# A change to a kernel

A Trainium2 kernel in raw Bass. Each change is traced through the code before it is run; then its result is given, and at the end why.

## The inputs

From the reference program:

~~~python
D_MODEL = 1024
BATCH = 1
SEQ = 128
DEPTH = 4
DEC_BATCH = 1
DEC_SEQ = 512
PAST_LEN = 128
GRID_W = 64
N_MIXERS = 3
N_LAYERS_A = (DEPTH + 2) // 3
N_LAYERS_B = (DEPTH + 1) // 3
N_LAYERS_C = DEPTH // 3
N_MOD = 6
D_FF = 4 * D_MODEL
DEEPNORM_ALPHA = (2.0 * DEPTH) ** 0.25
DEEPNORM_BETA = (8.0 * DEPTH) ** -0.25
LN_EPS = 1e-5
RW_HEAD = 64
RW_HEADS = D_MODEL // RW_HEAD
RW_DECAY_RANK = 64
RW_ICL_RANK = 64
RW_GATE_RANK = 128
RW_GN_EPS = 64e-5
AT_HEAD = 64
AT_HEADS = D_MODEL // AT_HEAD
AT_KV_HEADS = AT_HEADS // 4
Q_BLOCK = 128
ROPE_THETA = 10000.0
DN_HEADS = 8
DN_HEAD_K = D_MODEL // DN_HEADS
DN_HEAD_V = D_MODEL // DN_HEADS
DN_CONV = 3
DN_CHUNK = 64
kernel_name = 'hybrid_dit_rwkv7_gqa_gdn_step'
~~~

The reference program's inputs, by name, type and shape:

~~~text
x_prompt: float32 [1, 128, 1024]
x_sample: float32 [1, 512, 1024]
state_rwkv: float32 [1, 2, 2, 16, 64, 64]
cache_k: float32 [1, 1, 128, 4, 64]
cache_v: float32 [1, 1, 128, 4, 64]
state_delta: float32 [1, 1, 2, 8, 128, 128]
c: float32 [1, 1024]
c_ctx: float32 [1024]
w_mod: float32 [4, 1024, 6144]
b_mod: float32 [4, 6144]
ln_g: float32 [4, 2, 1024]
ln_b: float32 [4, 2, 1024]
w_fc1: float32 [4, 1024, 4096]
w_fc2: float32 [4, 4096, 1024]
rw_mu: float32 [2, 6, 1024]
rw_wrkv: float32 [2, 3, 1024, 1024]
rw_w0: float32 [2, 2, 1024]
rw_w1: float32 [2, 2, 1024, 64]
rw_w2: float32 [2, 2, 64, 1024]
rw_a0: float32 [2, 2, 1024]
rw_a1: float32 [2, 2, 1024, 64]
rw_a2: float32 [2, 2, 64, 1024]
rw_g1: float32 [2, 1024, 128]
rw_g2: float32 [2, 128, 1024]
rw_kk: float32 [2, 1024]
rw_ka: float32 [2, 1024]
rw_rk: float32 [2, 16, 64]
rw_gn_g: float32 [2, 1024]
rw_gn_b: float32 [2, 1024]
rw_wo: float32 [2, 1024, 1024]
at_wqkv: float32 [1, 1024, 1536]
at_qn: float32 [1, 64]
at_kn: float32 [1, 64]
at_wo: float32 [1, 1024, 1024]
dn_win: float32 [1, 1024, 4128]
dn_conv: float32 [1, 3, 3072]
dn_alog: float32 [1, 2, 8]
dn_dtb: float32 [1, 2, 8]
dn_ng: float32 [1, 128]
dn_wo: float32 [1, 1024, 1024]
~~~

## The kernel

This version passes the check below. Parts that the changes do not touch are left out, as marked.

~~~python
from contextlib import ExitStack, contextmanager
import concourse.bass as bass
import numpy as np
from concourse import mybir
F32 = mybir.dt.float32
F32R = mybir.dt.float32r
I32 = mybir.dt.int32
ACT = mybir.ActivationFunctionType
ALU = mybir.AluOpType
AX = mybir.AxisListType
P = 128
D = 1024
DEPTH = 4
NB = D // P
LAT, CTX = 512, 128
T = LAT + CTX
# ... lines 17 to 24 left out
HALF_DECAY = float(np.exp(-0.5))
RW_LAYERS = 2
RW_HEADS, DN_HEADS = 16, 8
AT_HEADS, AT_KV, HD = 16, 4, 64
HW = T + 4
H_LAT = slice(1, 1 + LAT)
H_CTX = slice(2 + LAT, 2 + LAT + CTX)
S_LAT = slice(0, LAT)
S_CTX = slice(LAT, T)
TT = 2 * T
NCHUNK = T // C
NLAT = LAT // C
GROUP = 4
NGROUP = NCHUNK // 2
LEVELS = 5
K_ID, K_BO, K_ONE = 0, 128, 256
# ... lines 41 to 51 left out
    same = r[:, None] // C == r[None, :] // C
# ... lines 53 to 62 left out
        at = K_LV + n * P
# ... lines 64 to 90 left out
        key, _, n = name.partition(":")
# ... lines 92 to 98 left out
def buffers(nc):
    with ExitStack() as stack:
        count = [0]
        def sb(name, *shape, dt=F32):
            return stack.enter_context(nc.sbuf_tensor(unique(name), [P, *shape], dt))
        def banks(n):
            return [stack.enter_context(nc.psum_tensor(unique(f"bank{b}"), [P, 512], F32)) for b in range(n)]
        yield sb, banks
# ... lines 107 to 112 left out
def start(nc, g):
    with phase(nc, "loaded", "sig") as s, nc.Block() as block:
        @block.sync
        def _(sp):
            sp.dma_start(g.x[:, :, :], blocks(g.d["x_t"])).then_inc(s["loaded"], 16)
            sp.dma_start(g.const[:, :], g.d["consts"]).then_inc(s["loaded"], 16)
# ... lines 119 to 143 left out
def modulation(nc, g, n_slabs):
    slabs = list(range(n_slabs))
    with buffers(nc) as (sb, banks), phase(
# ... lines 147 to 149 left out
        bank = banks(4)
        with nc.Block() as block:
            @block.sync
            def _(sp):
                sp.dma_start(sel[:, :], g.d["mod_sel"]).then_inc(s["sel_loaded"], 16)
                for n, slab_n in enumerate(slabs):
# ... lines 156 to 160 left out
            def _(pe):
                def columns_of(n):
# ... lines 163 to 165 left out
                    for m in range(MOD_BLOCKS):
                        last = nc.tensor.matmul(bank[2 + n % 2][:, 2 * m:2 * m + 2], rows[:, n % 2, m * P:(m + 1) * P], sel[:, :],
# ... lines 168 to 171 left out
                for n in range(len(slabs)):
# ... lines 173 to 175 left out
                    for k in range(NB):
                        kr = slice(32 * (k % 4), 32 * (k % 4) + 32)
                        last = nc.tensor.matmul(bank[n % 2][kr, :], silu32[:, k, :], ring[:, n % MOD_RING, k, :], start=(k < 4),
# ... lines 179 to 184 left out
            def _(act):
                for n in range(len(slabs)):
# ... lines 187 to 189 left out
                    nc.scalar.copy(rows[:, n % 2, :], bank[n % 2][:, :]).then_inc(s["rows_ready"], 1)
            @block.vector
            def _(dve):
# ... lines 193 to 195 left out
                for n, slab_n in enumerate(slabs):
                    dve.wait_ge(s["cols_ready"], n + 1)
                    here = slice(slab_n * MOD_BLOCKS, (slab_n + 1) * MOD_BLOCKS)
                    for c in range(2):
                        last = nc.vector.tensor_tensor(g.mods[:, here, c:c + 1].rearrange("p n o -> p (n o)"),
                                                       bank[2 + n % 2][:, c:2 * MOD_BLOCKS:2], g.bmod[:, here], ALU.add)
# ... lines 202 to 204 left out
def modulate_blocks(dve, nc, g, ready, scale, shift, done=None):
    for b in range(NB):
        ready(b)
        for c, (hs, xs) in enumerate(((H_LAT, S_LAT), (H_CTX, S_CTX))):
            last = nc.vector.tensor_scalar(g.h[:, b, hs], g.x[:, b, xs], g.mods[:, scale + b, c:c + 1],
# ... lines 210 to 218 left out
HALF = T // 2
UNITS = 4
class Splitter:
# ... lines 222 to 237 left out
    def product(self, acc, n, m, k, x_hi, x_lo, first, end):
        parts = ((self.hi, x_hi), (self.hi, x_lo), (self.lo, x_hi))
        for q, (wt, x) in enumerate(parts):
# ... lines 241 to 244 left out
def token_parts(buf, b):
    return ((buf[:, b, H_LAT], S_LAT), (buf[:, b, H_CTX], S_CTX))
def projection(nc, g, w, n_pairs, out=None, keep=None, mix=None, load=None):
    PER = 2
    n_pass = n_pairs // PER
    names = SPLIT_SEMS + ["stored:4", "mixed", f"src_loaded:{NB}"]
    with buffers(nc) as (sb, banks), phase(nc, *names) as s:
# ... lines 252 to 255 left out
        bank = banks(8)
        acc = [(bank[2 * u], bank[2 * u + 1]) for u in range(UNITS)]
        def source(b):
            if mix is not None:
                return token_parts(src, b % 2)
            return ((src[:, b, :], slice(0, T)),) if load is not None else token_parts(g.h, b)
        with nc.Block() as block:
# ... lines 263 to 290 left out
            def _(act):
                act.sem_inc(s["evacuated"], UNITS)
                for b in range(NB):
# ... lines 294 to 297 left out
                    for ap, cols in source(b):
                        last = nc.scalar.copy(x_hi[:, b, cols], ap)
# ... lines 300 to 302 left out
                if keep is None:
                    for u in range(UNITS):
                        act.sem_inc(s["stored"][u], 16)
                def block_(i, more):
                    for n in range(PER):
                        if n < PER - 1 or more:
                            ring.upper(act, i, PER, n + 1)
                        for m in range(2):
                            u = 2 * n + m
                            act.wait_ge(s["mm_done"], at(i, UNITS, u + 5))
                            if keep is None:
                                act.wait_ge(s["stored"][u], at(i, 16, 16))
# ... lines 315 to 320 left out
                            if keep is None:
                                act.wait_ge(s["evacuated"], at(i, UNITS, u + 5))
                                act.dma_start(slab(out, i * UNITS + u), stage[:, u, :]).then_inc(s["stored"][u], 16)
# ... lines 324 to 326 left out
                if keep is None:
                    for u in range(UNITS):
                        act.wait_ge(s["stored"][u], 16 * (n_pass + 1))
            @block.vector
            def _(dve):
                def lower(b):
                    dve.wait_ge(s["hi_ready"], b + 1)
                    for ap, cols in source(b):
                        last = nc.vector.tensor_tensor(x_lo[:, b, cols], ap, x_hi[:, b, cols].bitcast(F32), ALU.subtract)
# ... lines 336 to 358 left out
def mlp(nc, g, w, delta):
    QUARTERS, PER = NFB // NB, 8
    names = SPLIT_SEMS + ["cleared", "added", "link", "hidden"]
    PASS_UNITS = 2 * PER
    with buffers(nc) as (sb, banks), phase(nc, *names) as s:
# ... lines 364 to 367 left out
        bank = banks(8)
        acc = [(bank[2 * u], bank[2 * u + 1]) for u in range(UNITS)]
        with nc.Block() as block:
# ... lines 371 to 393 left out
            def _(act):
                act.sem_inc(s["evacuated"], UNITS)
                for b in range(NB):
                    for ap, cols in token_parts(g.h, b):
                        last = nc.scalar.copy(x_hi[:, b, cols], ap)
# ... lines 399 to 401 left out
                def block_(i, more):
                    for n in range(PER):
                        if n < PER - 1 or more:
                            ring.upper(act, i, PER, n + 1)
                        for m in range(2):
                            u = 2 * n + m
                            act.wait_ge(s["mm_done"], at(i, PASS_UNITS, u + 5))
                            row_used = s["added"] if u < 2 or u >= NB + 2 else s["hidden"]
# ... lines 410 to 416 left out
                block_(QUARTERS - 1, False)
            @block.vector
            def _(dve):
                dve.sem_inc(s["wl_ready"], 2)
                dve.sem_inc(s["added"], NB)
                for b in range(NB):
                    dve.wait_ge(s["hi_ready"], b + 1)
                    for ap, cols in token_parts(g.h, b):
                        last = nc.vector.tensor_tensor(x_lo[:, b, cols], ap, x_hi[:, b, cols].bitcast(F32), ALU.subtract)
                    last.then_inc(s["src_ready"], 1)
                    if b == 3:
                        ring.rest(dve, 0, PER, 0)
                nc.vector.memset(delta[:, :, :], 0.0).then_inc(s["cleared"], 1)
                dve.wait_ge(s["cleared"], 1)
                def block_(i, more):
                    link = Link(dve, s["link"], i, 2 * NB)
                    for n in range(PER):
                        if n < PER - 1 or more:
                            ring.rest(dve, i, PER, n + 1)
                        for m in range(2):
                            u = 2 * n + m
                            row = stage[:, u % 2, :]
                            dve.wait_ge(s["evacuated"], at(i, PASS_UNITS, u + 5))
                            if u < NB:
                                link(nc.vector.tensor_tensor(row, row, row, ALU.mult))
                                link(nc.vector.tensor_copy(y_hi[:, u, :], row))
                                nc.vector.tensor_tensor(y_lo[:, u, :], row, y_hi[:, u, :].bitcast(F32),
                                                        ALU.subtract).then_inc(s["hidden"], 1)
                            else:
                                nc.vector.tensor_tensor(delta[:, u - NB, :], delta[:, u - NB, :], row,
                                                        ALU.add).then_inc(s["added"], 1)
                    link.end()
                with dve.Fori(0, QUARTERS - 1) as i:
# ... lines 450 to 465 stand in the diff
            @block.sync
            def _(sp):
                if nxt is None:
                    for b in range(NB):
                        sp.wait_ge(s["gained"], b + 1)
                        sp.dma_start(g.d["y_out"][b], g.x[:, b, :]).then_inc(s["stored"], 16)
                    sp.wait_ge(s["stored"], 16 * NB)
            @block.gpsimd
            def _(pool):
                if not first:
                    nc.gpsimd.tensor_scalar(past[:, :], g.vec[:, col - NG:col], ALPHA, None, ALU.mult).then_inc(s["past_cols"], 1)
                if nxt is not None:
                    scale, shift = (g.mods[:, at_:at_ + NB, :] for at_ in nxt)
                    wide = lambda ap: ap.unsqueeze(2).to_broadcast([P, NB, 2])
                    nc.gpsimd.tensor_tensor(mul[:, :, :], scale, wide(gain), ALU.mult).then_inc(s["next_cols"], 1)
                    nc.gpsimd.tensor_tensor(add[:, :, :], scale, wide(bias), ALU.mult).then_inc(s["next_cols"], 1)
                    pool.wait_ge(s["next_cols"], 2)
                    nc.gpsimd.tensor_tensor(add[:, :, :], add[:, :, :], shift, ALU.add).then_inc(s["next_cols"], 1)
            @block.scalar
            def _(act):
# ... lines 486 to 504 stand in the diff
                    act.wait_ge(s["scaled"], b + 1)
                    if nxt is None:
                        nc.scalar.activation(g.x[:, b, :], g.x[:, b, :], ACT.Identity, scale=gain[:, b:b + 1],
                                             bias=bias[:, b:b + 1]).then_inc(s["gained"], 1)
                    else:
                        for c, (hs, xs) in enumerate(((H_LAT, S_LAT), (H_CTX, S_CTX))):
                            nc.scalar.activation(g.h[:, b, hs], g.x[:, b, xs], ACT.Identity, scale=mul[:, b, c:c + 1],
                                                 bias=add[:, b, c:c + 1])
            @block.tensor
# ... lines 514 to 529 stand in the diff
                    dve.wait_ge(s["gated"], b + 1)
                    nc.vector.scalar_tensor_tensor(g.x[:, b, :], g.x[:, b, :], ALPHA if first else past[:, b:b + 1], dl[:, b, :],
# ... lines 532 to 543 stand in the diff
    yield buf[:, :, 0, :], chunked(plain)
    yield buf[:, 0:NLAT, 1, :], chunked(plain[:, S_LAT][:, ::-1])
    yield buf[:, NLAT:NCHUNK, 1, :], chunked(plain[:, S_CTX][:, ::-1])
def unit(u, hh):
    return GROUP * (u // 2) + 2 * hh + u % 2
def flat4(ap):
    return ap.rearrange("p u n -> p (u n)")
INVERSE_SEMS = ["first_t", "first_n_ps", "xx_ready", "y_ps", "ly_ready", "x_ps", "inv_ready"]
PER_GROUP = dict(first_t=2, first_n_ps=2, xx_ready=2 + 2 * (LEVELS - 1), y_ps=2 * LEVELS, ly_ready=2 * LEVELS,
                 x_ps=2 * LEVELS, inv_ready=2)
def group_at(i, j, name, k):
    return at(i, PER_GROUP[name] * NGROUP, PER_GROUP[name] * j + k)
def invert_first_pe(pe, nc, g, s, w, i, j, h):
    pe.wait_ge(s["first_t"], group_at(i, j, "first_t", h + 1))
    for n in range(2):
        last = nc.tensor.transpose(w.y_bank[h][:, (2 + n) * P:(3 + n) * P], w.x0[h][:, 1, n, :], g.ident)
    last.then_inc(s["first_n_ps"], 1)
def invert_pe(pe, nc, g, s, w, i, j, more, between):
    for lv in range(LEVELS):
        xx = [w.xx[:, h] if lv else w.x0[h] for h in range(2)]
        for h in range(2):
            pe.wait_ge(s["xx_ready"], group_at(i, j, "xx_ready", 2 * lv + h + 1))
            if lv == LEVELS - 1 and more:
                invert_first_pe(pe, nc, g, s, w, i, j + 1, h)
            for n in range(2):
                last = nc.tensor.matmul(w.y_bank[h][:, n * P:(n + 1) * P], w.lt[:, j % 2, 2 * h + n, :], xx[h][:, 0, n, :],
                                        start=True, stop=True)
            last.then_inc(s["y_ps"], 1)
        for h in range(2):
            pe.wait_ge(s["ly_ready"], group_at(i, j, "ly_ready", 2 * lv + h + 1))
            if lv == 0 and j:
                pe.wait_ge(s["inv_ready"], group_at(i, j - 1, "inv_ready", h + 1))
            for n in range(2):
                last = nc.tensor.matmul(w.x_bank[h][:, (2 + n) * P:(3 + n) * P], w.y[:, h, n, :], xx[h][:, 1, n, :],
# ... lines 578 to 624 left out
def token_shift(nc, g):
    with phase(nc, "neighbours") as s, nc.Block() as block:
        @block.vector
        def _(dve):
            nc.vector.memset(g.xx[:, :, :], 0.0).then_inc(s["neighbours"], 1)
            for edge in (slice(0, 1), slice(H_LAT.stop, H_CTX.start), slice(H_CTX.stop, HW)):
# ... lines 631 to 639 left out
def low_rank(nc, g, j, low):
    with buffers(nc) as (sb, banks), phase(nc, "loaded", "mixed", "mm_done", "evacuated") as s:
        wt = sb("low_w", 3, NB, P)
        xi = sb("low_x", 2, NB, HW)
        bank = banks(4)
        with nc.Block() as block:
# ... lines 646 to 650 left out
            def _(dve):
                for n, m in enumerate((1, 4, 5)):
# ... lines 653 to 660 left out
            def _(pe):
                pe.wait_ge(s["loaded"], 16)
                for n in range(3):
# ... lines 664 to 666 left out
                    for k in range(NB):
                        nc.tensor.matmul(bank[2 * (n % 2)][:, :], wt[:, n, k, :], xi[:, n % 2, k, H_LAT],
                                         start=(k == 0), stop=(k == NB - 1))
                        last = nc.tensor.matmul(bank[2 * (n % 2) + 1][:, 0:CTX], wt[:, n, k, :], xi[:, n % 2, k, H_CTX],
# ... lines 671 to 673 left out
            def _(act):
                for n, fn in enumerate((ACT.Tanh, ACT.Copy, ACT.Sigmoid)):
                    act.wait_ge(s["mm_done"], n + 1)
                    nc.scalar.activation(low[:, n, S_LAT], bank[2 * (n % 2)][:, :], fn)
                    nc.scalar.activation(low[:, n, S_CTX], bank[2 * (n % 2) + 1][:, 0:CTX], fn).then_inc(s["evacuated"], 1)
# ... lines 679 to 706 left out
        at = TB_LVI + n * C
# ... lines 708 to 727 left out
def steps_at(e, s, n=None):
    first = s * 2 * C if e else LAT if s == 0 else (s - 1) * 2 * C
    return slice(first, first + 2 * C) if n is None else slice(first + n * C, first + (n + 1) * C)
def both_ways(plain):
    return (plain, plain[:, ::-1])
def rwkv_heads(nc, g, j, low, first_slab, MODS):
# ... lines 734 to 742 left out
    with buffers(nc) as (sb, banks), phase(nc, *names) as s:
# ... lines 744 to 765 left out
        prod_bank, (y_bank, x_bank, xt_bank, c_bank, o_bank, m_bank) = (lambda b: (b[0:2], b[2:8]))(banks(8))
        i64 = table[:, TB_I64:TB_I64 + C]
        rows = [slice(0, C), slice(C, P)]
        col = lambda i, n: hcols[:, i, n:n + 1]
        four = lambda bank: bank[:, 0:4 * C]
        flat = lambda ap: ap.rearrange("p u c -> p (u c)")
        decay_at = lambda e, first: eb[:, e, :, first:first + C]
        halves = (slice(0, HALF), slice(HALF, T))
        blocks_at = (slice(0, 3 * P), slice(3 * P, T))
# ... lines 775 to 786 left out
        with nc.Block() as block:
# ... lines 788 to 837 left out
            def _(pool):
# ... lines 839 to 846 left out
                def root(out, sums, tmp, wide, done, n):
                    neg, sqr = tmp[:, 0, :], tmp[:, 1, :]
                    link = Link(pool, done, n, ROOT_LINKS)
                    link(nc.gpsimd.tensor_scalar(neg, sums[:, :], -0.5, None, ALU.mult))
# ... lines 851 to 857 left out
                def prologue(i, q):
                    p = i % 2
                    if q == 1:
                        pool.wait_ge(s["k_guess"], 2 * i + 2)
                        root(nkr, nk, newton_k, wide, s["k_root"], i)
                    for e, when in enumerate((3, 5)):
# ... lines 864 to 866 left out
                    for e, when in enumerate((7, 9)):
# ... lines 868 to 888 left out
                for t, level, c, q in positions():
# ... lines 890 to 902 left out
                    if 1 <= c and q == Q_VSUM:
                        pool.wait_ge(s["v_guess"], 2 * c)
                        root(nvr, nv, newton_v, wide, s["v_root"], c - 1)
            @block.scalar
            def _(act):
                def square(i):
                    act.wait_ge(s["rk_loaded"], 32 * (i + 1))
                    nc.scalar.activation(sq[:, :], rk[:, 1, :], ACT.Square, scale=col(i, W_KK)).then_inc(s["squared"], 1)
                def prologue(i, c, q):
                    p = i % 2
                    if q == Q_KSUM:
# ... lines 914 to 916 left out
                        nc.scalar.activation(nk[:, :], m_bank[:, 0:10], ACT.Identity, bias=g.eps_nrm).then_inc(s["m_free"], 1)
                    for e in range(2):
                        for h in range(2):
                            if q == Q_RATE[2 * e + h]:
# ... lines 921 to 923 left out
                                out = both_ways(ld[:, e, :])[e][:, halves[h]]
                                nc.scalar.activation(out, m_bank[:, 0:HALF], ACT.Tanh, bias=half[:, i, e:e + 1],
                                                     scale=0.5).then_inc(s["m_free"], 1)
                            if q == Q_ICL[2 * e + h]:
                                act.wait_ge(s["m_ps"], turn[c, q] + 1)
                                out = both_ways(bk[:, p, 0, e, :])[e][:, halves[h]]
                                nc.scalar.activation(out, m_bank[:, 0:HALF], ACT.Tanh, bias=half[:, i, 2 + e:3 + e],
                                                     scale=0.5).then_inc(s["m_free"], 1)
                    for e, (when_in, when_inv, when_key) in enumerate(((6, 7, 9), (8, 9, 12))):
                        if q == when_in:
# ... lines 934 to 938 left out
                            nc.scalar.activation(decay_at(e, 1), chunked(gc[:, e, :]), ACT.Exp,
                                                 scale=-0.5 * HALF_DECAY).then_inc(s["decay_in"], 1)
                        if q == when_inv:
                            nc.scalar.activation(gc[:, e, :], gc[:, e, :], ACT.Exp,
                                                 scale=0.5 * HALF_DECAY).then_inc(s["decay_inv"], 1)
                        if q == when_key:
                            act.wait_ge(s["m_free"], turn[c, Q_ICL[2 * e + 1]] + 1)
                            nc.scalar.activation(bk[:, p, 1, e, :], bk[:, p, 0, e, :], ACT.Identity, bias=ka2[:, i, 1:2],
                                                 scale=ka2[:, i, 0:1]).then_inc(s["key_gain"], 1)
                    for h in range(2):
                        if q == Q_GATE[h]:
# ... lines 950 to 952 left out
                            nc.scalar.copy(gate[:, p, halves[h]], m_bank[:, 0:HALF]).then_inc(s["m_free"], 1)
                def epilogue(i, c, q):
                    for h in range(2):
                        if q == Q_CENTRE[h]:
# ... lines 957 to 960 left out
                            nc.scalar.copy(cent[:, halves[h]], m_bank[:, 0:HALF]).then_inc(s["m_free"], 1)
                    if q == Q_VSUM:
# ... lines 963 to 965 left out
                        nc.scalar.activation(nv[:, :], m_bank[:, 0:10], ACT.Identity, bias=g.eps_gn,
                                             scale=1.0 / C).then_inc(s["m_free"], 1)
# ... lines 968 to 1010 left out
            def _(pe):
                pe.wait_ge(s["coefs"], 6)
                pe.wait_ge(s["cols_loaded"], 32)
                def products(n, m):
# ... lines 1015 to 1023 left out
                    for e in range(2):
                        at_ = steps_at(e, sg, m)
                        for left in range(2):
                            for hr in rows:
                                c0 = (2 * e + left) * P
# ... lines 1029 to 1031 left out
                def tokens(n, m):
# ... lines 1033 to 1035 left out
                    for e in range(2):
                        at_ = steps_at(e, sg, m)
                        v = vv[:, p, e, :]
                        for q, src in enumerate((bk[:, p, 1, e, :], v, bk[:, p, 0, e, :])):
                            for hr in rows:
                                c0 = (3 * e + q) * C
# ... lines 1042 to 1152 left out
                def spread(wide, h):
# ... lines 1154 to 1157 left out
                def prologue(i, c, q):
# ... lines 1159 to 1172 left out
                    for h in range(2):
                        if q == Q_KNORM[h]:
                            pe.wait_ge(s["m_free"], turn[c, q])
                            pe.wait_ge(s["k_root"], ROOT_LINKS * (i + 1))
                            spread(wide, h).then_inc(s["m_ps"], 1)
# ... lines 1178 to 1186 left out
                def epilogue(i, c, q):
                    for h in range(2):
# ... lines 1189 to 1193 left out
                        if q == Q_VNORM[h]:
                            pe.wait_ge(s["m_free"], turn[c, q])
                            pe.wait_ge(s["v_root"], ROOT_LINKS * (i + 1))
                            spread(wide, h).then_inc(s["m_ps"], 1)
# ... lines 1198 to 1412 left out
def normed_rotated(nc, g):
    NQK = 10
    names = ["passed", "const", "loaded:2", "squares", "sums", "root", "normed", "swapped", "link", "link_first", "done", "stored:2", "cache"]
    with buffers(nc) as (sb, banks), phase(nc, *names) as s:
# ... lines 1417 to 1419 left out
        bank = banks(8)
        ss = [(bank[2 * b], bank[2 * b + 1]) for b in range(2)]
        sw = [(bank[4 + 2 * b], bank[5 + 2 * b]) for b in range(2)]
        with nc.Block() as block:
            @block.sync
            def _(sp):
                sp.dma_start(tab[:, :, :], g.d["rope_t"]).then_inc(s["const"], 16)
                sp.dma_start(perm[:, :], g.d["rope_perm"]).then_inc(s["const"], 16)
# ... lines 1428 to 1430 left out
                def store(n, b):
                    sp.dma_start(slab(g.d["qk_rot"], n), out[:, b, :]).then_inc(s["stored"][b], 16)
                for b in range(2):
                    sp.sem_inc(s["stored"][b], 16)
# ... lines 1435 to 1443 left out
                for b in range(2):
                    sp.wait_ge(s["stored"][b], 16 * (NQK // 2 + 1))
                for b in range(2):
                    sp.dma_start(g.d["kv_out"][b], g.d["qk_rot"][8 + b, :, S_CTX]).then_inc(s["cache"], 16)
                    sp.dma_start(g.d["kv_out"][2 + b], g.d["qkv"][10 + b, :, S_CTX]).then_inc(s["cache"], 16)
                sp.wait_ge(s["cache"], 64)
            @block.scalar
            def _(act):
                with act.Fori(0, NQK // 2) as i:
                    for b in range(2):
                        act.wait_ge(s["loaded"][b], at(i, 32, 32))
                        nc.scalar.activation(sq[:, b, :], qb[:, b, :], ACT.Square).then_inc(s["squares"], 1)
                        act.wait_ge(s["sums"], at(i, 2, b + 1))
                        lat, ctx = ss[b]
                        nc.scalar.activation(rn[:, b, S_LAT], lat[:, :], ACT.Sqrt, bias=g.eps_nrm, scale=1.0 / HD)
                        nc.scalar.activation(rn[:, b, S_CTX], ctx[:, 0:CTX], ACT.Sqrt, bias=g.eps_nrm,
                                             scale=1.0 / HD).then_inc(s["root"], 1)
            @block.tensor
            def _(pe):
                def sums(i, b):
                    pe.wait_ge(s["squares"], at(i, 2, b + 1))
                    lat, ctx = ss[b % 2]
                    nc.tensor.matmul(lat[:, :], g.mask(K_BO), sq[:, b % 2, S_LAT], start=True, stop=True)
                    nc.tensor.matmul(ctx[:, 0:CTX], g.mask(K_BO), sq[:, b % 2, S_CTX], start=True, stop=True).then_inc(s["sums"], 1)
                def pair(i, more):
                    for b in range(2):
# ... lines 1470 to 1474 left out
                        nc.tensor.matmul(ctx[:, 0:CTX], perm[:, :], qb[:, b, S_CTX], start=True, stop=True).then_inc(s["swapped"], 1)
                pe.wait_ge(s["const"], 32)
# ... lines 1477 to 1481 left out
            def _(dve):
                dve.wait_ge(s["const"], 32)
                with dve.Fori(0, NQK // 2) as i:
                    link = Link(dve, s["link"], i, 6)
                    for b in range(2):
                        dve.wait_ge(s["root"], at(i, 2, b + 1))
# ... lines 1488 to 1491 left out
                        dve.wait_ge(s["stored"][b], at(i, 16, 16))
# ... lines 1493 to 1498 left out
def attention_heads(nc, g):
# ... lines 1500 to 1503 left out
    with buffers(nc) as (sb, banks), phase(nc, *names) as s:
# ... lines 1505 to 1509 left out
        with ExitStack() as stack:
# ... lines 1511 to 1518 left out
            with nc.Block() as block:
                @block.sync
                def _(sp):
                    sp.sem_inc(s["stored"], 16)
                    with sp.Fori(0, AT_KV) as i:
                        wait_alone(sp, s["stored"], at(i, 16, 16), s["passed"])
# ... lines 1525 to 1531 left out
                        sp.dma_start(g.d["mixed_heads"][bass.ds(i * GROUPS, GROUPS)].rearrange("h c t -> c h t"),
                                     o4[0:HD, :, :]).then_inc(s["stored"], 16)
                    sp.wait_ge(s["stored"], 16 * (AT_KV + 1))
                @block.tensor
                def _(pe):
                    def scores(i, n):
                        h, q = tiles[n]
                        cols, _ = keys_of(q)
# ... lines 1540 to 1547 left out
                        else:
                            nc.tensor.matmul(out[:, 0, 0:P], qs, kt[0:HD, cols], start=True, stop=True).then_inc(s["scores"], 1)
# ... lines 1550 to 1580 left out
                def _(act):
                    with act.Fori(0, AT_KV) as i:
# ... lines 1583 to 1592 left out
                        for n, (h, q) in enumerate(tiles):
# ... lines 1594 to 1597 left out
                            nc.scalar.activation(pb[:, n % 2, 0:width], flat(sc[n % 2])[:, 0:width], ACT.Exp, scale=SCALE,
                                                 bias=mx[:, n:n + 1], accum_out=rsum[:, n:n + 1]).then_inc(s["exps"], 1)
# ... lines 1600 to 1632 left out
C_END = 4 * NCHUNK
N_COLS = 10
def delta_gates(nc, g):
# ... lines 1636 to 1638 left out
    with buffers(nc) as (sb, banks), phase(nc, *names) as s:
# ... lines 1640 to 1644 left out
        cols = sb("cols", DN_HEADS, C_END)
        rate = sb("rate", 2)
        bank = banks(4)
        pairs = lambda r0: rows[H8, r0:r0 + TT].rearrange("p (u e c) -> p u e c", u=NCHUNK, e=2)
        with nc.Block() as block:
            @block.sync
            def _(sp):
# ... lines 1652 to 1659 left out
                for h in range(DN_HEADS):
                    sp.dma_start(g.d["dn_cols"][h], cols[:, h, :]).then_inc(s["stored"], 16)
                sp.dma_start(g.d["dn_rows"], rows[H8, :]).then_inc(s["stored"], 16)
                sp.wait_ge(s["stored"], 16 * (DN_HEADS + 1))
            @block.tensor
            def _(pe):
# ... lines 1666 to 1671 left out
                pe.wait_ge(s["scaled"], 4)
# ... lines 1673 to 1680 left out
            def _(act):
                act.wait_ge(s["mm_done"], 1)
                nc.scalar.copy(raw[0:4 * DN_HEADS, S_LAT], bank[0][0:4 * DN_HEADS, :])
                nc.scalar.copy(raw[0:4 * DN_HEADS, S_CTX], bank[1][0:4 * DN_HEADS, 0:CTX]).then_inc(s["out"], 1)
                act.wait_ge(s["rate"], 1)
                nc.scalar.activation(tmp[H8, :, :], tmp[H8, :, :], ACT.Exp, scale=-1.0).then_inc(s["exps"], 1)
                nc.scalar.activation(rate[H8, :], small[H8, 0:2], ACT.Exp).then_inc(s["exps"], 1)
                act.wait_ge(s["exps"], 1)
                nc.scalar.activation(tmp[H8, :, :], tmp[H8, :, :], ACT.Ln, bias=g.const[H8, K_ONE:K_ONE + 1]).then_inc(s["exps"], 1)
                nc.scalar.activation(ab[H8, 1, :, :], ab[H8, 1, :, :], ACT.Sigmoid).then_inc(s["exps"], 1)
                act.wait_ge(s["sums"], 1)
                nc.scalar.activation(rows[H8, R_EG:R_EG + TT], rows[H8, R_G:R_G + TT], ACT.Exp).then_inc(s["decays"], 1)
                nc.scalar.activation(rows[H8, R_EL:R_END].rearrange("p (u e) -> p u e", e=2), pairs(R_G)[:, :, :, C - 1],
                                     ACT.Exp).then_inc(s["decays"], 1)
                act.wait_ge(s["sums"], 2)
                nc.scalar.activation(ed[H8, :], ed[H8, :], ACT.Exp).then_inc(s["scaled"], 1)
                for n in range(4):
                    act.wait_ge(s["cols_ps"], n + 1)
                    nc.scalar.copy(cols[:, :, n * NCHUNK:(n + 1) * NCHUNK].rearrange("p h u -> p u h"),
                                   bank[2 + n % 2][:, 0:NCHUNK * DN_HEADS].rearrange("p (u h) -> p u h", h=DN_HEADS)).then_inc(s["cols_out"], 2)
            @block.vector
            def _(dve):
# ... lines 1703 to 1721 left out
                nc.vector.tensor_tensor_scan(rows[H8, R_G:R_G + TT], g.const[H8, K_SCAN:K_SCAN + TT], nb[H8, :], 0.0,
                                             ALU.mult, ALU.add).then_inc(s["sums"], 1)
                dve.wait_ge(s["sums"], 1)
                nc.vector.tensor_tensor(ed[H8, :].rearrange("p (n c) -> p n c", c=C),
                                        rows[H8, R_G:R_G + TT].rearrange("p (n c) -> p n c", c=C)[:, :, C - 1:C]
                                        .to_broadcast([DN_HEADS, 2 * NCHUNK, C]),
                                        rows[H8, R_G:R_G + TT].rearrange("p (n c) -> p n c", c=C), ALU.subtract).then_inc(s["sums"], 1)
                dve.wait_ge(s["decays"], 2)
                nc.vector.tensor_scalar(nb[H8, :], rows[H8, R_EG:R_EG + TT], -1.0, None, ALU.mult).then_inc(s["scaled"], 3)
DN_PAIRS = DN_HEADS // 2
# ... lines 1732 to 1767 left out
def delta_heads(nc, g):
# ... lines 1769 to 1776 left out
    with buffers(nc) as (sb, banks), phase(nc, *names) as s:
# ... lines 1778 to 1784 left out
        cols, el, taps = sb("cols", DN_PAIRS, 2, C_END), sb("el", DN_PAIRS, 2, 2 * NCHUNK), sb("taps", DN_PAIRS, 2 * N_COLS)
        sq, wide = sb("sq", 2, T), spare_wide
        sums, roots, tmp_n = sb("sums", 2, 10), sb("roots", 2, 10), sb("newton", 2, 2, 10)
# ... lines 1788 to 1804 left out
        parts = ((H_LAT, S_LAT), (H_CTX, S_CTX))
# ... lines 1806 to 1826 left out
        with nc.Block() as block:
# ... lines 1828 to 1893 left out
            def _(pool):
# ... lines 1895 to 1907 left out
                def root(h):
# ... lines 1909 to 1914 left out
                    scale, scale2 = (buf[:, i % 3, 5 * hh:5 * hh + 5] for buf in (q_scale, q_scale2))
# ... lines 1916 to 1984 left out
            def _(act):
                def first_tap(h, n):
# ... lines 1987 to 1991 left out
                    nc.scalar.activation(cv[:, hh, n, 1:HW - 1], xin[:, n, 0:HW - 2], ACT.Identity, scale=f).then_inc(s["tap0"], 1)
# ... lines 1993 to 1997 left out
                def square_of(h, n):
# ... lines 1999 to 2002 left out
                    nc.scalar.activation(sq[:, n, :], nat[n][:, i % 2, hh, :], ACT.Square, scale=0.5).then_inc(s["squares"], 1)
                def prologue(i, c, q):
# ... lines 2005 to 2015 left out
                    if q == 6:
                        act.wait_ge(s["biased"], i + 1)
                        low, decay = dm[:, i % 2, :, :, 0:C], dm[:, i % 2, :, :, C:P]
                        nc.scalar.activation(decay.rearrange("p u e c -> p (u e) c"), low.rearrange("p u e c -> p (u e) c"),
                                             ACT.Exp).then_inc(s["decay"], 1)
                def epilogue(i, c, q):
                    for hh, when in enumerate((9, 11)):
                        if q == when:
# ... lines 2024 to 2026 left out
                            nc.scalar.activation(z[:, hh, :], os_[:, hh, :], ACT.Square, scale=P ** -0.5).then_inc(s["o_squares"], 1)
                    for hh, when in enumerate((16, 19)):
                        if q == when:
# ... lines 2030 to 2033 left out
                            nc.scalar.activation(zt[:, :], z[:, hh, :], ACT.Tanh, scale=0.5).then_inc(s["z_tanh"], 1)
# ... lines 2035 to 2084 left out
            def _(pe):
# ... lines 2086 to 2106 left out
                def products(n):
# ... lines 2108 to 2112 left out
                    for m in range(2):
                        for e in range(2):
                            q = qn[:, i % 2, :, natural(e, sg)]
                            q = (q[:, :, ::-1] if e else q)[:, :, m * C:(m + 1) * C]
                            for part in range(2):
                                for hh in range(2):
                                    c0 = (2 * m + e) * P + part * C
# ... lines 2120 to 2184 left out
                def outputs_before(n, m):
# ... lines 2186 to 2192 left out
                    for e in range(2):
                        for hh in range(2):
                            c0 = m * 4 * C + e * P + hh * C
# ... lines 2196 to 2207 left out
                def outputs_after(n, m):
                    for e in range(2):
                        c0 = m * 4 * C + e * P
# ... lines 2211 to 2221 left out
                def spread(a, h):
# ... lines 2223 to 2225 left out
                def prologue(i, c, q):
                    for hh in range(2):
                        if q == DQ_SUM[hh]:
                            pe.wait_ge(s["p_free"], turn[c, q])
                            pe.wait_ge(s["squares"], 2 * (2 * i + hh) + 2)
                            sums_of(sq)
                    if q == DQ_COLS:
                        pe.wait_ge(s["p_free"], turn[c, q])
                        pe.wait_ge(s["root"], DN_ROOT_LINKS * 2 * (i + 1))
                        for e, turned in enumerate((g.ident, flip)):
                            for p, chunk in enumerate(rows):
                                for hh, hr in enumerate(rows):
                                    c0 = 10 * (2 * e + p)
# ... lines 2239 to 2241 left out
                def epilogue(i, c, q):
# ... lines 2243 to 2246 left out
                    if q in DQ_YSPREAD:
# ... lines 2248 to 2250 left out
                        spread(hh, part).then_inc(s["p_ps"], 1)
# ... lines 2252 to 2290 left out
            def _(dve):
# ... lines 2292 to 2357 left out
                def silu_of(h, n):
                    i, hh = divmod(h, 2)
                    dve.wait_ge(s["tanh"], 3 * h + DN_ORDER.index(n) + 1)
                    if i >= 2 and hh == 0:
                        past = NGROUP * (i - 1)
                        if n == 0:
                            dve.wait_ge(s["q_decayed"], past)
                            dve.wait_ge(s["p_ps"], work[past - 2, 1] + 1)
                        if n == 1:
                            dve.wait_ge(s["o_ps"], past)
                            dve.wait_ge(s["k_turned"], past)
                        if n == 2:
                            dve.wait_ge(s["p_ps"], work[past - 1, 0] + 1)
                            dve.wait_ge(s["v_turned"], past)
# ... lines 2372 to 2381 left out
                def guess(h, got):
                    dve.wait_ge(s["p_ps"], got)
                    if h:
                        dve.wait_ge(s["root"], DN_ROOT_LINKS * h)
                    nc.vector.tensor_scalar(sums[:, 0, :], sum_ps, g.eps_nrm, None, ALU.add).then_inc(s["p_free"], 1)
                    dve.wait_ge(s["p_free"], got)
                    first_guess(s["guess"], 2 * h, 0)
                def output_guess(i, got):
                    dve.wait_ge(s["p_ps"], got)
                    dve.wait_ge(s["root"], DN_ROOT_LINKS * 2 * (i + 1))
                    if i:
                        dve.wait_ge(s["y_root"], DN_YROOT_LINKS * i)
                    nc.vector.tensor_tensor(sums[:, 1, :], sum_ps, q_scale2[:, i % 3, :], ALU.mult).then_inc(s["p_free"], 1)
                    dve.wait_ge(s["p_free"], got)
                    nc.vector.tensor_scalar(sums[:, 1, :], sums[:, 1, :], g.eps_nrm, None, ALU.add).then_inc(s["y_guess"], 1)
# ... lines 2397 to 2509 left out
        g.x, g.const, g.vec = sb("x", NB, T), sb("const", K_END), sb("vec", V_END)
        g.mods = sb("mods", DEPTH * 6 * NB, 2)
        g.ident, g.mean_w = g.mask(K_ID), g.mask(K_MEAN)
        g.eps_ln, g.eps_gn, g.eps_nrm = (g.const[:, K_EPS + n:K_EPS + n + 1] for n in range(3))
# ... lines 2514 to 2557 left out
def rwkv_layout(a):
# ... lines 2559 to 2561 left out
    for j in range(n_j):
# ... lines 2563 to 2566 left out
        cols = [a["rw_w0"][j, 0], a["rw_w0"][j, 1], a["rw_a0"][j, 0], a["rw_a0"][j, 1], a["rw_kk"][j],
# ... lines 2568 to 2662 left out
~~~

## The check

Each version is built for the chip and then run in the instruction-level simulator with its race detector on. The run must end, and the outputs must be finite and agree with the reference within bounds. A version can fail by a data race, a semaphore race, a deadlock, NaN or inf, wrong values, a read of memory that it has not written, or a refusal by the build. The simulator fills memory that was never written with NaN and refuses most reads of bytes that still belong to an earlier tile. The race detector takes semaphore waits and drains, with what follows from them, as order. Queue order serves between TensorE's matmuls and transposes, except in the row-tile case below; on another engine it does not order a compute instruction's write after an earlier compute instruction's read, whatever the distance. It also counts as data races, when nothing orders them, two engines on one PSUM bank and 32-partition quadrant, reads included; two matmuls from different row tiles of one tiling mode into one bank and quadrant; and two Pool instructions in which different Q7 cores both read or both write the same 16 partitions, the cores being counted from each operand's start partition. A wait on an engine's compute instruction covers its earlier compute instructions. Most reads of SBUF or PSUM bytes last written under another tensor's name are refused, padding included.

## Change 1, to the kernel above

~~~diff
--- before.py
+++ after.py
@@ -450,16 +450,17 @@
                     block_(i, True)
                 block_(QUARTERS - 1, False)
 def norm(nc, g, delta, layer, sub, gate, nxt):
-    NG = 2 * NB
+    NG, W = 2 * NB, T // 4
     col = V_LN + (layer * 2 + sub) * NG
-    names = ["past_cols", "next_cols", "gated", "added", "sums", "centred", "squares", "variances", "logs", "root",
-             "scaled", "gained", "stored"]
+    names = ["past_cols", "next_cols", "gated", "added", "sums", "centred", "squares", "variances", "deviation", "root", "chosen",
+             "spread", "scaled", "gained", "stored"]
     with buffers(nc) as (sb, banks), phase(nc, *names) as s:
         dl = delta
-        rs = sb("rstd", T)
-        past, mul, add, tiny = sb("past", NG), sb("next_scale", NB, 2), sb("next_shift", NB, 2), sb("tiny", 1)
-        mean_l, mean_c, var_l, var_c = banks(4)
-        parts = ((S_LAT, mean_l, var_l, LAT), (S_CTX, mean_c, var_c, CTX))
+        dev, choice = sb("deviation", W), sb("choice", 4, P)
+        past, mul, add = sb("past", NG), sb("next_scale", NB, 2), sb("next_shift", NB, 2)
+        mean_l, mean_c, var, rstd_front, rstd_back = banks(5)
+        parts = ((S_LAT, mean_l, LAT), (S_CTX, mean_c, CTX))
+        halves = ((slice(0, 3 * W), rstd_front[:, 0:3 * W]), (slice(3 * W, T), rstd_back[:, 0:W]))
         first = layer == 0 and sub == 0
         gain, bias = g.vec[:, col:col + NB], g.vec[:, col + NB:col + NG]
         with nc.Block() as block:
@@ -486,19 +487,15 @@
                 if not first:
                     act.wait_ge(s["past_cols"], 1)
                 for b in range(NB):
-                    for c, (cols, _, _, _) in enumerate(parts):
+                    for c, (cols, _, _) in enumerate(parts):
                         last = nc.scalar.activation(dl[:, b, cols], dl[:, b, cols], ACT.Identity, scale=g.mods[:, gate + b, c:c + 1],
                                                     bias=0.0 if first else past[:, NB + b:NB + b + 1])
                     last.then_inc(s["gated"], 1)
-                nc.scalar.activation(tiny[:, :], g.const[:, K_ONE:K_ONE + 1], ACT.Ln)
                 for b in range(NB):
                     act.wait_ge(s["centred"], b + 1)
                     nc.scalar.activation(dl[:, b, :], g.x[:, b, :], ACT.Square).then_inc(s["squares"], 1)
                 act.wait_ge(s["variances"], 1)
-                for cols, _, var, n in parts:
-                    nc.scalar.activation(rs[:, cols], var[:, 0:n], ACT.Ln, bias=g.eps_ln).then_inc(s["logs"], 1)
-                act.wait_ge(s["logs"], 2)
-                nc.scalar.activation(rs[:, :], rs[:, :], ACT.Exp, scale=-0.5).then_inc(s["root"], 1)
+                nc.scalar.activation(dev[:, :], var[:, 0:W], ACT.Sqrt, bias=g.eps_ln).then_inc(s["deviation"], 1)
                 if nxt is not None:
                     act.wait_ge(s["next_cols"], 3)
                 for b in range(NB):
@@ -514,16 +511,28 @@
             def _(pe):
                 for b in range(NB):
                     pe.wait_ge(s["added"], b + 1)
-                    for cols, mean, _, n in parts:
+                    for cols, mean, n in parts:
                         last = nc.tensor.matmul(mean[:, 0:n], g.mean_w, g.x[:, b, cols], start=(b == 0), stop=(b == NB - 1))
                 last.then_inc(s["sums"], 1)
                 for b in range(NB):
                     pe.wait_ge(s["squares"], b + 1)
-                    for cols, _, var, n in parts:
-                        last = nc.tensor.matmul(var[:, 0:n], g.mean_w, dl[:, b, cols], start=(b == 0), stop=(b == NB - 1))
+                    for j in range(4):
+                        last = nc.tensor.matmul(var[32 * j:32 * j + 32, 0:W], g.mean_w[:, 0:32], dl[:, b, j * W:(j + 1) * W],
+                                                start=(b == 0), stop=(b == NB - 1))
                 last.then_inc(s["variances"], 1)
+                pe.wait_ge(s["chosen"], 2)
+                pe.wait_ge(s["root"], 1)
+                for j in range(4):
+                    bank, c0 = (rstd_front, j * W) if j < 3 else (rstd_back, 0)
+                    last = nc.tensor.matmul(bank[:, c0:c0 + W], choice[:, j, :], dev[:, :], start=True, stop=True)
+                last.then_inc(s["spread"], 1)
             @block.vector
             def _(dve):
+                nc.vector.memset(choice[:, :, :], 0.0).then_inc(s["chosen"], 1)
+                dve.wait_ge(s["chosen"], 1)
+                for j in range(4):
+                    last = nc.vector.memset(choice[32 * j:32 * j + 1, j, :], 1.0)
+                last.then_inc(s["chosen"], 1)
                 if not first:
                     dve.wait_ge(s["past_cols"], 1)
                 for b in range(NB):
@@ -532,12 +541,16 @@
                                                    ALU.mult, ALU.add).then_inc(s["added"], 1)
                 dve.wait_ge(s["sums"], 1)
                 for b in range(NB):
-                    for cols, mean, _, n in parts:
+                    for cols, mean, n in parts:
                         last = nc.vector.tensor_tensor(g.x[:, b, cols], g.x[:, b, cols], mean[:, 0:n], ALU.subtract)
                     last.then_inc(s["centred"], 1)
-                dve.wait_ge(s["root"], 1)
+                dve.wait_ge(s["deviation"], 1)
+                nc.vector.reciprocal(dev[:, :], dev[:, :]).then_inc(s["root"], 1)
+                dve.wait_ge(s["spread"], 1)
                 for b in range(NB):
-                    nc.vector.tensor_tensor(g.x[:, b, :], g.x[:, b, :], rs[:, :], ALU.mult).then_inc(s["scaled"], 1)
+                    for cols, rstd in halves:
+                        last = nc.vector.tensor_tensor(g.x[:, b, cols], g.x[:, b, cols], rstd, ALU.mult)
+                    last.then_inc(s["scaled"], 1)
 def chunked(ap):
     return ap.rearrange("p (u c) -> p u c", c=C)
 def by_direction(buf, plain):
~~~

### Trace

1. Hunks in order.
- Setup: `W = T // 4` = 160. Semaphores drop `logs` and gain `deviation`, `chosen`, `spread`. Buffers drop `rs`, `tiny` and gain `dev` [128,160], `choice` [128,4,128]. Banks go from 4 to 5: `mean_l, mean_c, var, rstd_front, rstd_back`. `parts` becomes a 3-tuple; `halves` is new.
- ACT: the warming Ln goes, and Ln plus Exp become one Sqrt from `var` into `dev`.
- PE: the variance becomes four 32-column matmuls per block into quadrants of `var`; four matmuls with `choice` then write the rstd banks.
- DVE: memsets of `choice`; `reciprocal` of `dev` in place; the scaling reads PSUM in two column ranges.

2. Names and space. Are there leftovers of the old tuple? Every printed loop over `parts` now unpacks three, and `rs`, `tiny`, `logs` have no remaining user in the printed lines of `norm`. SBUF loses 2560 + 4 bytes per partition and gains 640 + 2048, so growth is 124 bytes. Five banks of eight are opened, while `projection` and `mlp` open eight of their own, so no bank is held outside. Two more semaphores are taken, against the 256 on the core, of which some are reserved; `phase` itself is left out.

3. Variance matmuls. For j = 0, `var[0:32, 0:160]` receives `g.mean_w[:, 0:32].T @ dl[:, b, 0:160]`; for j = 3, `var[96:128, 0:160]` receives tokens 480:640. K is 128, M is 32, N is 160; 640 bytes fit one bank. Output starts are 0, 32, 64, 96, legal column tiles. The same form, 32 output partitions under a 128-row contraction, stands in `modulation` as `bank[n % 2][kr, :]`.

Does j = 1 with start=True at b = 0 clear j = 0's bits? The Trainium skill's PSUM page gives the zero region as the bank times the written 32-partition quadrants, so each group clears only its own quadrant. Blocks b = 1..7 then accumulate on 160 set columns. Could four matmuls into one bank be a row-tile conflict? All use all 128 rows, so they differ in column tile only, and the quadrants are disjoint.

4. Are 32 columns of `mean_w` enough? The old code wrote the mean of all 1024 features to all 128 partitions from this matrix and subtracted it per partition. For that to be right, every column must hold the same weight. The first 32 columns therefore give the full variance on each of 32 partitions. The constant's contents are left out, but that use fixes them.

5. ACT Sqrt. `act.wait_ge(s["variances"], 1)` follows the increment on the last matmul, b = 7, j = 3. PE matmuls complete in program order, so all quadrants are finished. The read `var[:, 0:W]` covers 128 partitions by 160 columns, all written. Output `dev` is SBUF fp32, and the bias is the [P,1] operand `g.eps_ln`. Value: sqrt(var + eps), positive. Partition 32j+r holds tokens 160j..160j+159.

6. `choice`. The DVE memset of zero increments `chosen` to 1; DVE waits for 1; four memsets at partitions 0, 32, 64, 96 write 1.0 over 128 columns; the last raises `chosen` to 2. The write-after-write is ordered by the wait. The four small memsets touch different partitions and different j. PE waits for `chosen` 2, and a wait on an engine's compute instruction covers its earlier compute instructions. No other engine increments this semaphore, so neither wait can be met by something else.

7. Reciprocal and spread. DVE waits `deviation` 1 and rewrites `dev` in place, raising `root` to 1. PE waits `root` 1 and reads `dev[:, :]` whole. Output m, token t for j is the sum over p of choice[p,j,m] times dev[p,t], equal to dev[32j,t]. All 128 partitions of `dev` are finite, so the zeros add zero. For j = 0, 1, 2 the columns of `rstd_front` are 0:160, 160:320, 320:480; j = 3 goes to `rstd_back` 0:160. That matches `halves`: 0:480 and 480:640, so tokens land in place.

Do the later start=True matmuls in `rstd_front` spoil the earlier ones? They clear bits, not data, and each group is a single matmul; no later accumulation follows. Hence j = 0's 160 values survive. The operands are fp32 and the weight is 1.0, so no low-precision accumulation enters.

8. Scaling. `g.x` (SBUF) and `rstd` (PSUM) go into `tensor_tensor`: only one PSUM tensor input, which the PSUM page allows. Output is SBUF. DVE waits `spread` 1, on the last matmul, so the three earlier ones are covered. PE writes no bank after that, so DVE reads meet no PE access to the rstd banks.

9. Removed waits. The old `dve.wait_ge(s["root"], 1)` also ordered the scaling write of `g.x[:, b, :]` after ACT's Square read of it. Is that order kept? `deviation` is incremented by an ACT instruction after all eight Squares, so the wait covers them. DVE reading its own centred data: ACT waited for `centred` 8 before the last Square, and `deviation` carries that back. Centred ranges 0:512 and 512:640 differ from 0:480 and 480:640, but all are covered by `centred` 8. PE's reads of `g.x` ended before `sums`.

The old ACT wait on `logs` served the in-place Exp; with one Sqrt nothing rewrites `dev` on ACT.

10. PSUM engine pairs at other moments. DVE reads `mean_l`/`mean_c` while PE may already write `var` for early blocks: different banks. ACT reads `var` only after PE's last write there, and PE next writes the rstd banks. DVE does not touch `var`.

11. Consumers. ACT's final activations wait `scaled` b+1; it is raised by the second half's instruction, which covers the first half. Both the `nxt is None` and the other branch read all 640 columns after that. The sync stores still wait on `gained`.

12. Cycle check. PE variance needs `squares`, which needs `centred`, which needs `sums`; then `variances` → `deviation` → `root` → `spread` → `scaled`. Every step waits on an earlier one, and the memsets come first on DVE with no outside wait. No cycle appears. Sqrt is already used by `normed_rotated`, so the function is available; the Ln warm-up affected time only.

13. Weighing. No fault survives. The riskiest new access is the DVE scaling of `g.x` against ACT's earlier Square reads, closed by `dve.wait_ge(s["deviation"], 1)`; next is the quadrant accumulation in `var`, closed by the per-quadrant zero region. A small residue lies in the builder's handling of fp32 column tiles and in unseen constants. The forecast is a pass.

Verdict before the run: it passes the check (chance of passing: 93 in 100).

### Result

The version passed the check. It also gave the right result on a Trainium2 chip.

## Why change 1 passed

A near version failed with a data race:

~~~text
RaceCondition: Serialization hazard (Pool instruction with Q7 core 0 writing SBUF partitions 32-47 then Pool instruction with Q7 core 2 writing SBUF partitions 32-47): the earlier instruction is Pool instruction #382 and engine Pool is only synchronized with Pool instructions through #380 when the current instruction issues; two Q7 cores both reading, or both writing, the same 16 SBUF partitions at the same time can corrupt data and hang the Pool engine (seen on trn2 hardware). Make the Pool engine wait for the earlier instruction's completion before it issues the current one.
Earlier instruction:
[cut]
~~~

From that version to this one:

~~~diff
--- before.py
+++ after.py
@@ -474,9 +474,4 @@
             @block.gpsimd
             def _(pool):
-                nc.gpsimd.memset(choice[:, :, :], 0.0).then_inc(s["chosen"], 1)
-                pool.wait_ge(s["chosen"], 1)
-                for j in range(4):
-                    last = nc.gpsimd.memset(choice[32 * j:32 * j + 1, j, :], 1.0)
-                last.then_inc(s["chosen"], 1)
                 if not first:
                     nc.gpsimd.tensor_scalar(past[:, :], g.vec[:, col - NG:col], ALPHA, None, ALU.mult).then_inc(s["past_cols"], 1)
@@ -534,4 +529,9 @@
             @block.vector
             def _(dve):
+                nc.vector.memset(choice[:, :, :], 0.0).then_inc(s["chosen"], 1)
+                dve.wait_ge(s["chosen"], 1)
+                for j in range(4):
+                    last = nc.vector.memset(choice[32 * j:32 * j + 1, j, :], 1.0)
+                last.then_inc(s["chosen"], 1)
                 if not first:
                     dve.wait_ge(s["past_cols"], 1)
~~~

The easiest place to break is filling `choice`. Four memsets each start at partition 32j and cover one partition: `choice[32 * j:32 * j + 1, j, :]`.

In the near version they ran on Pool. By the settled rule, Q7 cores are counted from the operand's start partition, so a memset starting at 32 puts core 0 on partitions 32-47. A Pool operand starting at 0 gives those partitions to core 2. The message names exactly that: core 0, then core 2, both writing 32-47, with the earlier instruction #382 and Pool synchronized only through #380. Likely #380 is the zeroing memset, covered by `pool.wait_ge(s["chosen"], 1)`, #382 is the j = 1 memset, and the later one is a full-width Pool write such as `mul`. The message does not name that later one, and the bytes need not overlap. No Pool wait on the second `chosen` increment stood between them.

Here the memsets are `nc.vector.memset`, so Pool keeps only its full-width operations and the differing core counts are gone. On Vector, `dve.wait_ge(s["chosen"], 1)` orders the zeroing before the ones, and `pe.wait_ge(s["chosen"], 2)` orders all of them before the matmuls read `choice`.

The trace in hindsight. The forecast was right. Step 6 decided it: it follows `chosen` through 1 and 2 on Vector, which orders zeroing, ones and the matmul reads. It does not ask what the engine choice prevents, though the code's Vector memsets make the Pool rule inapplicable. Recounted: SBUF 2688 against 2564 bytes, growth 124; semaphores 15 against 13; variance quadrants at 0, 32, 64, 96; columns 0:480 and 480:640. Step 4 inferred the contents of `mean_w`, which are left out; the right result settles that 32 of its columns suffice on these inputs. The chip run also settles the doubt in step 13 about fp32 column tiles for this kernel.

To carry over. When a change adds Pool compute instructions with a nonzero start partition, map the Q7 cores from each operand's start and look for a Pool wait or drain before the next Pool instruction that gives those 16 partitions to another core, both reading or both writing them; moving such memsets to Vector avoids this, provided semaphores still order them before their reader.
